# A change to a kernel

A Trainium2 kernel in raw Bass. Each change is traced through the code before it is run; then its result is given, and at the end why.

## The inputs

From the reference program:

~~~python
D_MODEL = 1024
BATCH = 1
SEQ = 512
DEPTH = 1
HEAD_DIM = 64
ROPE_DIM = HEAD_DIM // 4
ROPE_THETA = 500000.0
NORM_EPS = 1e-6
D_FF = 2816
NSA_HEADS = 8
NSA_KV_GROUPS = 2
NSA_HPG = NSA_HEADS // NSA_KV_GROUPS
CMP_BLOCK = 32
CMP_STRIDE = 16
CMP_HIDDEN = 2 * HEAD_DIM
SLC_BLOCK = 64
SLC_TOPN = 16
WIN = 512
Q_BLOCK = 128
FORCE = 1e9
DIL_PAIRS = ((128, 1), (512, 4), (2048, 16))
DIL_GROUPS = len(DIL_PAIRS)
DIL_HEADS = 4
DIL_BLOCK = 128
NSA_Q = NSA_HEADS * HEAD_DIM
NSA_KV = NSA_KV_GROUPS * HEAD_DIM
DIL_W = DIL_HEADS * HEAD_DIM
IN_SIZES = (NSA_Q, 6 * NSA_KV, 3 * NSA_HEADS, 3 * DIL_GROUPS * DIL_W, 2 * D_MODEL)
N_IN = sum(IN_SIZES)
NEG = -1e30
kernel_name = "hybrid_nsa_dilated_macaron_block"
_drawn_inputs = setup_inputs
def setup_inputs(seed: int = 0) -> dict:
    key = jax.random.key(seed)
    ks = jax.random.split(key, 20)
    f32 = jnp.float32
    def w(k, shape, fan_in):
        return jax.random.normal(k, shape, f32) * fan_in ** -0.5
    def gain(k, shape):
        return 1.0 + 0.02 * jax.random.normal(k, shape, f32)
    x = jax.random.normal(ks[0], (BATCH, SEQ, D_MODEL), f32)
    offset = jax.random.randint(ks[1], (BATCH, 1), 0, 4096, dtype=jnp.int32)
    positions = (offset + jnp.arange(SEQ, dtype=jnp.int32)[None, :]).astype(jnp.int32)
    return {
        "x": x,
        "positions": positions,
        "norm_ffn1": gain(ks[2], (DEPTH, D_MODEL)),
        "ffn1_w_in": w(ks[3], (DEPTH, D_MODEL, 2 * D_FF), D_MODEL),
        "ffn1_w_out": w(ks[4], (DEPTH, D_FF, D_MODEL), D_FF),
        "norm_mix": gain(ks[5], (DEPTH, D_MODEL)),
        "w_in": w(ks[6], (DEPTH, D_MODEL, N_IN), D_MODEL),
        "cmp_pos": 0.02 * jax.random.normal(ks[7], (DEPTH, 2, CMP_BLOCK, HEAD_DIM), f32),
        "cmp_w1": w(ks[8], (DEPTH, 2, CMP_BLOCK * HEAD_DIM, CMP_HIDDEN), CMP_BLOCK * HEAD_DIM),
        "cmp_w2": w(ks[9], (DEPTH, 2, CMP_HIDDEN, HEAD_DIM), CMP_HIDDEN),
        "w_branch_nsa": w(ks[10], (DEPTH, NSA_Q, D_MODEL), NSA_Q),
        "w_branch_dil": w(ks[11], (DEPTH, DIL_W, D_MODEL), DIL_W),
        "w_out": w(ks[12], (DEPTH, D_MODEL, D_MODEL), D_MODEL),
        "norm_ffn2": gain(ks[13], (DEPTH, D_MODEL)),
        "ffn2_w_in": w(ks[14], (DEPTH, D_MODEL, 2 * D_FF), D_MODEL),
        "ffn2_w_out": w(ks[15], (DEPTH, D_FF, D_MODEL), D_FF),
        "norm_final": gain(ks[16], (D_MODEL,)),
    }
def setup_inputs(seed=0):
    import zlib
    import numpy as np
    out = dict(_drawn_inputs(seed))
    spreads = {}
    factors = {'norm_ffn1': 6.455,
     'norm_mix': 8.0,
     'cmp_pos': 37.616,
     'norm_ffn2': 18.692,
     'norm_final': 8.163}
    for name, (base, spread) in spreads.items():
        noise = np.random.default_rng([zlib.crc32(name.encode()), seed]).standard_normal(out[name].shape)
        drawn = base * np.exp(spread * noise) if base else spread * noise
        out[name] = __import__('jax').numpy.asarray(drawn.astype(out[name].dtype))
    for name, factor in factors.items():
        out[name] = (out[name] * factor).astype(out[name].dtype)
    return out
~~~

## The kernel

This version passes the check below. Parts that the changes do not touch are left out, as marked.

~~~python
from contextlib import ExitStack
import numpy as np
import concourse.bass as bass
from concourse import mybir
ALU = mybir.AluOpType
ACT = mybir.ActivationFunctionType
AX = mybir.AxisListType
F32 = mybir.dt.float32
F32R = mybir.dt.float32r
BF16 = mybir.dt.bfloat16
I32 = mybir.dt.int32
P = 128
T = 512
D = 1024
FF = 2816
TT = T // P
# ... lines 17 to 43 left out
SLOT = 16 * P
# ... lines 45 to 71 left out
def build(nc, x, positions, norm_ffn1, ffn1_w_in, ffn1_w_out, norm_mix, w_in, cmp_pos, cmp_w1, cmp_w2,
# ... lines 73 to 75 left out
    with outer:
# ... lines 77 to 92 left out
        rstd_col = small("rstd_col", [P, TT])
# ... lines 94 to 114 left out
        xg_hi = at("xg_hi", [P, KD, T], block_at(2), F32R)
        xg_lo = at("xg_lo", [P, KD, T], block_at(4), F32R)
# ... lines 117 to 124 stand in the diff
        pu_lo = [at(f"pu_lo_{u}", [P, 4, T], block_at(b), F32R) for u, b in enumerate((11, 7))]
        scratch = at("scratch", [P, 4, T], block_at(12))
        raws = [w_raw[:, 0, 0:SLOT], w_raw[:, 1, 0:SLOT]]
        raws += [at(f"raw_{r}", [P, SLOT], block_at(12 + r))[:, :] for r in (2, 3, 4)]
# ... lines 129 to 162 left out
        ps = outer.enter_context(nc.psum_tensor("ps", [P, 8, T], F32))
        def ktiles(w):
            return w.rearrange("(k p) c -> p k c", p=P)
# ... lines 166 to 212 left out
        SEGMENTS, OPS = [], 0
        for kind, n in (("P", 0), ("U", 1), ("D", 0), ("U", 2), ("U", 3), ("D", 1), ("U", 4), ("U", 5), ("D", 2)):
            SEGMENTS.append((kind, n, OPS))
            OPS += {"P": 2, "U": 7, "D": 4}[kind]
        UNITS = 6
        assert (BASE[0] + OPS) % 2 == 0
        def first_op(kind, n):
            return next(g for k, m, g in SEGMENTS if (k, m) == (kind, n))
        def after(kind, n):
            at_ = next(i for i, seg in enumerate(SEGMENTS) if seg[:2] == (kind, n))
            return SEGMENTS[at_ + 1] if at_ + 1 < len(SEGMENTS) else None
        def before_unit(u):
            return ("D", u // 2 - 1) if u % 2 == 0 else ("U", u - 1) if u > 1 else ("P", 0)
        def cols_of(u):
            return 512 if u else 256
        def feature0(u):
# ... lines 229 to 239 stand in the diff
                return raws[4 - g]
            if kind == "U":
                return raw_of(n, OPERAND[g - g0])
            return raws[D_RAW[g - g0]][:, 0:ktiles_of(2 * n + (g - g0) % 2) * T]
        RAW_COUNT, raw_at = [0] * 5, {}
        for kind, n, g0 in SEGMENTS[1:]:
            for b, r in ((B11, 2), (B12, 3), (B22, 1), (B21, 0)) if kind == "U" else enumerate(D_RAW):
                RAW_COUNT[r] += 16
                raw_at[kind, n, b] = (r, RAW_COUNT[r])
        H1_BANKS, H2_BANKS = (0, 1, 4, 5), (2, 3, 6, 7)
        landed_at = []
        total = [0, 0]
# ... lines 252 to 287 left out
        rope_args = sem("rope_arguments_ready")
        rope_sines = sem("rope_sines_ready")
# ... lines 290 to 298 stand in the diff
            return up_sems[name], value + i * per_ffn[name]
        proj_psum = sem("projection_in_psum")
# ... lines 301 to 453 left out
        def wait_probs_t_free(eng, n):
            if n >= 2:
                eng.wait_ge(pv_psum, n - 1)
# ... lines 457 to 464 left out
                return [scratch[:, j, :] for j in range(4)]
            return [tmp_a[:, :], tmp_b[:, :], square[:, 0, :], square[:, 1, :]]
# ... lines 467 to 473 stand in the diff
            return lane(u, g, 1 if half else 3)
        def turned(u, half, g):
            return pu_hi[u % 2][:, 0:ktiles_of(u), (2 * g + half) * P:(2 * g + half + 1) * P], \
                pu_lo[u % 2][:, 0:ktiles_of(u), (2 * g + half) * P:(2 * g + half + 1) * P], \
                ps[:, 6 + g, 0:cols_of(u)].rearrange("p (k t) -> p k t", t=P)
        def op_slot_free(eng, i, g):
            if g < 2:
                if i:
                    done, value = release(N_UNITS - 2 + g)
                    eng.wait_ge(done, value)
                return
            kind, n, g0 = [seg for seg in SEGMENTS if seg[2] <= g - 2][-1]
            if kind == "P":
                eng.wait_ge(*up(i, "plain", 1 if g == 2 else 1 + TT))
            elif kind == "U":
                eng.wait_ge(*up(i, "product", 14 * (n - 1) + 2 * (g - 2 - g0) + 2))
            else:
                eng.wait_ge(*up(i, "down", 16 * n + 4 * (g - 2 - g0) + 4))
        def op_landed(eng, i, g, half):
            kind, n, g0 = [seg for seg in SEGMENTS if seg[2] <= g][-1]
            o = g - g0
            if kind == "P":
                eng.wait_ge(pair_landed[2 * o + half], 32 * (i + 1))
            elif half:
                return
# ... lines 499 to 509 stand in the diff
        def a_part(o, k, g):
            if o in sum_hi:
                return sum_hi[o][:, k, g, :], sum_lo[o][:, k, g, :]
            kt, tile = {A11: (k, 2 * g), A12: (4 + k, 2 * g), S4: (k, 2 * g + 1), A22: (4 + k, 2 * g + 1)}[o]
# ... lines 514 to 516 left out
        def sum_parts(o):
            raw = s3_raw[:, :, :, :] if o == S3 else by_half(xs, *{S1: (0, 1), S2: (0, 0), S4: (4, 0)}[o])
            if o == S4:
# ... lines 520 to 531 left out
        def load_pair(sp, i, h, wi):
            w = raws[4 - h // 2].rearrange("p (k c) -> p k c", k=4)[:, 2 * (h % 2):2 * (h % 2) + 2, :]
            for side in range(2):
                col = feature0(0) + FF * (1 - side)
                sp.dma_start(w[:, :, side * 256:side * 256 + 256],
                             ktiles(wi[0])[:, 2 * h:2 * h + 2, col:col + 256]).then_inc(pair_landed[h], 16)
        def load_x(eng, part, m0, m1, n):
            xv = x[0].rearrange("(t p) d -> p t d", p=P)
            for tt in range(0, TT, n):
                eng.dma_start(x_nat[:, tt:tt + n, m0 * P:m1 * P], xv[:, tt:tt + n, m0 * P:m1 * P]).then_inc(x_landed[part], 16)
        def load_up(sp, i, u, b, wi):
            n, k0 = cols_of(u), 4 * (b in (B21, B22))
            col = feature0(u) + FF * (b in (B11, B21))
            sp.dma_start(raw_of(u, b).rearrange("p (k c) -> p k c", k=4),
                         ktiles(wi[0])[:, k0:k0 + 4, col:col + n]).then_inc(raw_landed[raw_at["U", u, b][0]], 16)
        def down_part(i, d, o):
            return (o // 2, o % 2) if (i, d) == (1, 2) else (o % 2, o // 2)
        LAST_TILES = [(tt, h) for pair in ((0, 1), (2,), (3,)) for h in range(2) for tt in pair]
        def load_down(sp, i, d, o, wd):
            u, half = 2 * d + down_part(i, d, o)[0], down_part(i, d, o)[1]
            k0, nk = feature0(u) // P, ktiles_of(u)
            sp.dma_start(raws[D_RAW[o]][:, 0:nk * T].rearrange("p (k c) -> p k c", k=nk),
                         ktiles(wd[0])[:, k0:k0 + nk, half * T:half * T + T]).then_inc(raw_landed[D_RAW[o]], 16)
        def sync_up(sp, i, wi, wd):
# ... lines 556 to 591 stand in the diff
            return ps[:, 4 + m % 4, :]
        @block.sync
        def _(sp):
# ... lines 595 to 600 left out
            for b in (B11, B22, B21):
                load_up(sp, 0, 1, b, ffn1_w_in)
            sp.wait_ge(*up(0, "op_lo", 4))
            load_up(sp, 0, 1, B12, ffn1_w_in)
            sync_up(sp, 0, ffn1_w_in, ffn1_w_out)
            for u, (_, pieces, _) in enumerate(MU):
                if u == U_WO[2]:
                    sp.wait_ge(y_lo_ready, 6)
                    for h in range(4):
                        load_pair(sp, 1, h, ffn2_w_in)
                    load_up(sp, 1, 1, B11, ffn2_w_in)
                if u < 2:
                    sp.wait_ge(*up(0, "op_lo", 2 * (first_op("D", 2) + 2 if u else first_op("U", 5) + 7)))
                else:
                    sp.wait_ge(lo_ready, u - 1)
                load(sp, u, u % 2, pieces)
                if u == U_Q[0]:
                    sp.wait_ge(proj_read, 2)
# ... lines 619 to 624 left out
            load_up(sp, 1, 1, B22, ffn2_w_in)
            load_up(sp, 1, 1, B21, ffn2_w_in)
            sp.wait_ge(*up(1, "op_lo", 4))
            load_up(sp, 1, 1, B12, ffn2_w_in)
# ... lines 629 to 638 left out
        def pool_rope(pl, c):
# ... lines 640 to 658 left out
            nc.gpsimd.tensor_tensor(out_, a, b, ALU.add).then_inc(rope_done, 1)
# ... lines 660 to 667 left out
        def _(pl):
# ... lines 669 to 673 left out
            pl.wait_ge(*up(0, "op_lo", 2 * OPS))
# ... lines 675 to 687 left out
            pl.dma_start(gain_row[:, :, :].rearrange("p a c -> p (a c)"),
                         norm_final.rearrange("(a d) -> a d", a=1).broadcast_to([P, D])).then_inc(gain_row_landed, 16)
# ... lines 690 to 715 left out
        def act_gain(act, m):
            act.wait_ge(x_new, m + 1)
            nc.scalar.activation(xg_hi[:, m, :], xT[:, m, :], ACT.Copy, scale=gains[:, 2, m:m + 1]).then_inc(g_hi, 1)
            nc.scalar.activation(xs[:, m, :], xT[:, m, :], ACT.Copy,
                                 scale=gains[:, 2, m:m + 1]).then_inc(up_sems["xs_ready"], 1)
# ... lines 721 to 723 left out
        def act_exp(act, n):
# ... lines 725 to 728 left out
            if it[0] == "cmp":
                nc.scalar.activation(probs[:, e, :], probs[:, e, :], ACT.Exp, scale=SCALE).then_inc(exp_ready, 1)
# ... lines 731 to 746 left out
        def act_copy_probs(act, n):
# ... lines 748 to 751 left out
            if it[0] == "cmp":
                nc.scalar.activation(cmp_probs_t[:, :].rearrange("p (g k) -> p g k", g=2), ps[:, item_banks(n), :],
                                     ACT.Copy).then_inc(pt_act, 1)
            else:
                nk = width_of_item(it) if it[0] == "nsa" else T
                nc.scalar.activation(both[:, :, 0:nk], ps[:, item_banks(n), 0:nk], ACT.Copy).then_inc(pt_act, 1)
        def act_y(act, n):
# ... lines 759 to 762 left out
            nc.scalar.activation(dst, src, ACT.Copy).then_inc(y_read, 1)
# ... lines 764 to 769 left out
        def act_split_y(act, c):
            act.wait_ge(y_read, c + 1)
            act.wait_ge(scores_psum, N_NSA + CLS)
            nc.scalar.activation(y_parts[c][0][:, :], y[:, c, :], ACT.Copy).then_inc(y_hi_ready, 1)
# ... lines 774 to 795 left out
        def act_op_half(act, i, g, half):
# ... lines 797 to 800 left out
            nc.scalar.activation(w_hi[:, (BASE[i] + g) % 2, part], op_raw(g)[:, part],
                                 ACT.Copy).then_inc(up_sems["op_hi"], 1)
# ... lines 803 to 811 stand in the diff
                act.wait_ge(*up(i, "transposed", 4 * (u - 1) + 2 + g + 1))
            else:
                act.wait_ge(*up(i, "prod1" if n == 0 else "prod2", 2 * (u - 1) + g + 1))
            if u == 1 and n < 2:
# ... lines 816 to 822 stand in the diff
                act.wait_ge(*up(i, "a_lo", 4))
# ... lines 824 to 836 stand in the diff
            if o == S4:
                act.wait_ge(*up(i, "plain", 1))
            elif o == S3 and i:
                act.wait_ge(wo_psum, KD)
            elif i:
                act.wait_ge(*up(i, "nat_psum", KD))
                act.wait_ge(g_lo, 3 * KD)
            raw, hi, _ = sum_parts(o)
            nc.scalar.activation(hi, raw, ACT.Copy).then_inc(up_sems["a_hi"], 1)
        def act_plain(act, i, u, g0):
            if i:
# ... lines 848 to 851 left out
                act_std(act, 2 * i)
# ... lines 853 to 865 stand in the diff
                nc.scalar.activation(prod_lane(0, tt % 2, tt // 2), ps[:, tt, 256:512], ACT.Silu,
                                     scale=rstd_col[:, tt:tt + 1]).then_inc(up_sems["silu_plain"], 1)
        def act_unit(act, i, u, g0):
# ... lines 869 to 877 stand in the diff
            if prev is not None:
# ... lines 879 to 886 left out
            act_op(act, i, g0 + 4)
# ... lines 888 to 895 stand in the diff
            act_silu12(act, i, u, 1)
        def act_down(act, i, d, g0):
            u = 2 * d + 1
            ends = after("D", d) is None
# ... lines 900 to 904 left out
            if i == 0 and d == 1:
                act.wait_ge(rope_args, 1)
                nc.scalar.activation(sin_t[:, :], sin_t[:, :], ACT.Sin, scale=0.5).then_inc(rope_sines, 1)
# ... lines 908 to 927 left out
        def act_nat(act, i, m):
            act.wait_ge(*up(i, "nat_psum", m + 1))
            nc.scalar.activation(x_nat[:, :, m * P:m * P + P], ps[:, 6 + m % 2, :].rearrange("p (t c) -> p t c", c=P),
                                 ACT.Copy).then_inc(up_sems["nat_ready"], 1)
        def act_nat_squares(act, i, half):
            act.wait_ge(*up(i, "nat_ready", 4 * half + 4))
            for tt in range(TT):
                if half or tt:
                    act.wait_ge(*up(i, "nat_squared", 4 * half + tt))
                nc.scalar.activation(square[:, 0, :], x_nat[:, tt, half * T:half * T + T], ACT.Square,
                                     accum_out=x_sums[:, half, tt:tt + 1]).then_inc(up_sems["nat_squared"], 1)
# ... lines 939 to 949 left out
        def act_final(act):
            sums, var, std = last_stats[:, 0:8], last_stats[:, 8:12], last_stats[:, 12:16]
            for n, (tt, half) in enumerate(LAST_TILES):
# ... lines 953 to 955 left out
                if half:
# ... lines 957 to 960 left out
                    nc.scalar.activation(normed[:, tt, 0:T], x_nat[:, tt, 0:T], ACT.Copy,
                                         scale=rstd_col[:, tt:tt + 1]).then_inc(fin_act, 1)
# ... lines 963 to 1018 left out
        chain = [0]
# ... lines 1020 to 1023 left out
        V = nc.vector
        def dve_split(dve, j, half=None):
# ... lines 1026 to 1031 left out
            lo = V.tensor_tensor(w_lo[:, s, c], w_raw[:, s, c], w_hi[:, s, c].bitcast(F32), ALU.subtract)
# ... lines 1033 to 1199 left out
        def dve_split_y(dve, c):
            dve.wait_ge(y_hi_ready, c + 1)
            V.tensor_tensor(y_parts[c][1][:, :], y[:, c, :], y_parts[c][0][:, :].bitcast(F32),
                            ALU.subtract).then_inc(y_lo_ready, 1)
# ... lines 1204 to 1225 left out
        def dve_op_half(dve, i, g, half):
            part, sl = op_part(g, half), (BASE[i] + g) % 2
            dve.wait_ge(*up(i, "op_hi", 2 * g + half + 1))
            V.tensor_tensor(w_lo[:, sl, part], op_raw(g)[:, part], w_hi[:, sl, part].bitcast(F32),
                            ALU.subtract).then_inc(up_sems["op_lo"], 1)
# ... lines 1231 to 1233 left out
        def dve_diff(dve, i, u):
            for b in (B12, B22):
                r, value = raw_at["U", u, b]
                dve.wait_ge(raw_landed[r], value + i * RAW_COUNT[r])
            kind, n = before_unit(u)
            if kind == "U":
# ... lines 1240 to 1267 stand in the diff
            V.scalar_tensor_tensor(out=lane(u, g, 3), in0=lane(u, g, 3), scalar=rstd_col[:, 2 * g:2 * g + 1],
                                   in1=lane(u, g, 0), op0=ALU.mult, op1=ALU.mult).then_inc(up_sems["prod1"], 1)
        def dve_turned(dve, i, u, half, g):
            dve.wait_ge(*up(i, "p_hi", 4 * u + 2 * half + g + 1))
            hi, lo, bank = turned(u, half, g)
            V.tensor_tensor(lo, bank, hi.bitcast(F32), ALU.subtract).then_inc(up_sems["p_lo"], 1)
        def dve_sum(dve, i, o):
            n = (S3, S1, S2, S4).index(o)
# ... lines 1276 to 1283 left out
            V.tensor_tensor(out_, x, y_, op).then_inc(up_sems["sum_ready"], 1)
        def dve_sum_lo(dve, i, o):
            dve.wait_ge(*up(i, "a_hi", SUMS.index(o) + 1))
            raw, hi, lo = sum_parts(o)
            V.tensor_tensor(lo, raw, hi.bitcast(F32), ALU.subtract).then_inc(up_sems["a_lo"], 1)
        def dve_plain(dve, i, u, g0):
# ... lines 1290 to 1303 left out
            if i:
                for o in SUMS[1:]:
                    dve_sum_lo(dve, i, o)
            for tt in range(TT):
                dve.wait_ge(*up(i, "silu_plain", tt + 1))
                out_ = prod_lane(0, tt % 2, tt // 2)
                V.scalar_tensor_tensor(out=out_, in0=ps[:, tt, 0:256], scalar=rstd_col[:, tt:tt + 1], in1=out_,
                                       op0=ALU.mult, op1=ALU.mult).then_inc(up_sems["prod2" if tt % 2 else "prod1"], 1)
            if i == 0:
# ... lines 1313 to 1319 stand in the diff
                dve_v21(dve, i, prev, 1)
            dve_op(dve, i, g0 + 1)
            if u == 1 and i == 0:
                for o in SUMS[1:]:
                    dve_sum_lo(dve, i, o)
# ... lines 1325 to 1369 stand in the diff
        def dve_add(dve, i, d, half, tt):
            if (i, d) == (1, 2):
                dve.wait_ge(*up(i, "down", 16 * d + 8 + LAST_TILES.index((tt, half)) + 1))
            else:
                dve.wait_ge(*up(i, "down", 16 * d + 4 * (2 * half + 1) + tt + 1))
# ... lines 1375 to 1379 left out
            V.scalar_tensor_tensor(out=x_nat[:, tt, cols], in0=ps[:, (H2_BANKS if half and (i, d) == (1, 2) else H1_BANKS)[tt], :], scalar=0.5, in1=x_nat[:, tt, cols],
                                   op0=ALU.mult, op1=ALU.add).then_inc(up_sems["added"], 1)
# ... lines 1382 to 1419 left out
        def dve_operands(dve, i):
            for m in range(KD):
                dve.wait_ge(wo_psum, m + 1)
                V.tensor_tensor(xT[:, m, :], ps[:, wo_bank(m), :], xT[:, m, :], ALU.add).then_inc(x_new, 1)
# ... lines 1424 to 1428 left out
        def dve_final(dve):
            sums, var, std, inv, t = (last_stats[:, a:a + n] for a, n in ((0, 8), (8, 4), (12, 4), (16, 4), (20, 4)))
            dve.wait_ge(gain_row_landed, 16)
            for n, (tt, half) in enumerate(LAST_TILES):
# ... lines 1433 to 1439 left out
                V.scalar_tensor_tensor(out=var[:, c], in0=sums[:, 4 + tt:4 + tt + 1], scalar=1.0 / D, in1=sums[:, c],
                                       op0=ALU.mult, op1=ALU.add).then_inc(fin_var, 1)
# ... lines 1442 to 1451 left out
        def _(dve):
# ... lines 1453 to 1502 left out
            for m in range(KD):
# ... lines 1504 to 1514 left out
                V.tensor_tensor(merged[m][1][:, :], ga, merged[m][0][:, :].bitcast(F32),
                                ALU.subtract).then_inc(m_lo, 1)
# ... lines 1517 to 1530 left out
        def three_pass(out, pairs, before=None, first=True, final=True):
# ... lines 1532 to 1550 left out
        def two_products(out, sl, before, low=None):
# ... lines 1552 to 1579 left out
        def pe_op_ready(pe, i, g, half):
            pe.wait_ge(*up(i, "op_lo", 2 * g + half + 1))
        def pe_turn(pe, i, u, half):
            for g in range(2):
                pe.wait_ge(*up(i, "prod2" if half else "prod1", 2 * u + g + 1))
# ... lines 1585 to 1590 left out
                for k in range(ktiles_of(u)):
                    last = nc.tensor.transpose(ps[:, 6 + g, k * P:k * P + P], prod_lane(u, half, g)[:, k * P:k * P + P], ident)
# ... lines 1593 to 1621 stand in the diff
                pe.wait_ge(x_new, 4)
            for k in range(KD):
# ... lines 1624 to 1632 left out
                if k == KD - 1:
                    pe.wait_ge(g_lo, KD * norm + KD)
                    for tt in range(TT):
# ... lines 1636 to 1638 left out
                        mm(ps[:, tt, :], xg_lo[:, k, tokens], wh, start=False, stop=True).then_inc(up_sems["plain"], 1)
# ... lines 1640 to 1647 left out
                if k == 3:
                    last.then_inc(up_sems["plain"], 1)
                if i == 0 and k == KD - 2:
                    pe_other_gains(pe)
        def pe_unit(pe, i, u, g0):
            n = cols_of(u)
            for o in range(7):
                sl = (BASE[i] + g0 + o) % 2
                if u == 1 and o in SUMS:
# ... lines 1657 to 1669 stand in the diff
                    last.then_inc(up_sems["product"], 1)
                if u % 2 and o < 2:
                    pe_turn(pe, i, u - 1, o)
        def pe_down_tile(pe, i, d, g0, o, tt, bank, start, stop):
            sl, part = (BASE[i] + g0 + o) % 2, 2 * d + down_part(i, d, o)[0]
            nk = ktiles_of(part)
            for k in range(nk):
                if tt == 0 and k % (nk // 2) == 0:
                    pe_op_ready(pe, i, g0 + o, k // (nk // 2))
                ph, pl = (p[part % 2][:, k, tt * P:tt * P + P] for p in (pu_hi, pu_lo))
                wh, wl = (w[:, sl, k * T:k * T + T] for w in (w_hi, w_lo))
                mm(bank, ph, wh, start=(k == 0 and start), stop=False)
                mm(bank, ph, wl, start=False, stop=False)
                last = mm(bank, pl, wh, start=False, stop=(stop and k == nk - 1))
            last.then_inc(up_sems["down"], 1)
        def pe_down(pe, i, d, g0):
# ... lines 1686 to 1688 left out
            for o in range(2 if ends_all else 4):
                if not ends_all and o == 1:
# ... lines 1691 to 1703 stand in the diff
                    pe_down_tile(pe, i, d, g0, o, tt, bank, ends_all or o % 2 == 0, not ends_all and o % 2 == 1)
                    if o == 0 and tt in ((1, 2) if d == 0 else (0, 2)):
# ... lines 1706 to 1716 left out
        def pe_turn_x(pe, m0):
            for m in range(m0, m0 + 4):
                if m == 0:
                    pe.wait_ge(*up(0, "v21", 2 * (UNITS - 1)))
# ... lines 1721 to 1725 left out
        def pe_nat(pe, i, m):
# ... lines 1727 to 1731 left out
            last.then_inc(up_sems["nat_psum"], 1)
        def pe_chunk(pe, c, part=(0, KD)):
            kind, u, i, name = CH[c]
            sl = u % 2
            bank = ps[:, bank_of(c), :]
# ... lines 1737 to 1909 left out
        def _(pe):
# ... lines 1911 to 1993 left out
            for k in range(KD):
                pe.wait_ge(m_lo, k + 1)
                for m in range(2):
                    last = three_pass(ps[:, m, :], [(wtile(sl, k * 256 + m * P), part_of(merged[k]))],
                                      first=k == 0, final=k == KD - 1)
# ... lines 1999 to 2021 left out
        args.append(nc.dram_tensor(name, a.shape, mybir.dt.from_np(a.dtype), kind="ExternalInput").ap())
# ... lines 2023 to 2031 left out
~~~

## The check

Each version is built for the chip and then run in the instruction-level simulator with its race detector on. The run must end, and the outputs must be finite and agree with the reference within bounds. A version can fail by a data race, a semaphore race, a deadlock, NaN or inf, wrong values, a read of memory that it has not written, or a refusal by the build. The simulator fills memory that was never written with NaN and refuses most reads of bytes that still belong to an earlier tile.

## Change 1, to the kernel above

~~~diff
--- before.py
+++ after.py
@@ -117,8 +117,8 @@
         xs = at("xs", [P, KD, T], block_at(10))
         x_nat = at("x_nat", [P, TT, D], block_at(8))
         normed = at("normed", [P, TT, D], block_at(2))
-        A11, S3, A12, S1, S4, S2, A22 = range(7)
-        SUMS = (S3, S1, S4, S2)
+        A11, S3, A12, S2, S1, S4, A22 = range(7)
+        SUMS = (S3, S2, S1, S4)
         sum_hi = {o: at(f"sum_hi_{o}", [P, 4, 2, P], block_at(b), F32R) for o, b in ((S3, 13), (S1, 1), (S2, 0))}
         sum_lo = {o: at(f"sum_lo_{o}", [P, 4, 2, P], block_at(b, 1), F32R) for o, b in ((S3, 13), (S1, 1), (S2, 0))}
         pu_hi = [at(f"pu_hi_{u}", [P, 4, T], block_at(b), F32R) for u, b in enumerate((10, 6))]
@@ -229,11 +229,11 @@
             return 512 * (u - 1) if u else 5 * 512
         def ktiles_of(u):
             return cols_of(u) // P
-        B11, B12, B21, B22, B_DIFF, B_MINUS = range(6)
+        B11, B12, B21, B22, B_DIFF, B_T2 = range(6)
         def raw_of(u, b):
-            return raws[{B11: 2, B12: 3, B22: 1, B21: 0, B_DIFF: 4, B_MINUS: 2}[b]]
-        OPERAND = (B11, B_DIFF, B21, B12, B22, B_MINUS, B21)
-        D_RAW = (3, 1, 2, 4)
+            return raws[{B11: 2, B12: 3, B22: 1, B21: 0, B_DIFF: 4, B_T2: 2}[b]]
+        OPERAND = (B11, B_DIFF, B21, B_T2, B12, B22, B21)
+        D_RAW = (4, 2, 3, 1)
         def op_raw(g):
             kind, n, g0 = [seg for seg in SEGMENTS if seg[2] <= g][-1]
             if kind == "P":
@@ -290,9 +290,8 @@
         raw_landed = [sem(f"ffn_raw_landed_{r}") for r in range(5)]
         pair_landed = [sem(f"ffn_first_weights_landed_{h}") for h in range(4)]
         per_ffn = {"xs_ready": KD, "sum_ready": 4, "a_hi": 4, "a_lo": 4, "nat_psum": 0, "nat_ready": 0, "nat_squared": TT,
-                   "plain": 1 + TT, "silu_plain": TT, "minus": 5, "diff": 5, "t1_ready": 5, "t2_ready": 5, "t4_ready": 5,
-                   "op_hi": 2 * OPS, "op_lo": 2 * OPS, "product": 70, "down": 48, "chain_copied": 30, "v11": 10, "w7": 10,
-                   "w5": 10, "e1": 10, "u12": 10, "y": 10, "v21": 10, "silu12": 10, "silu22": 10, "prod1": 12, "prod2": 12,
+                   "plain": 1 + TT, "silu_plain": TT, "diff": 5, "t1_ready": 5, "t2_ready": 5, "t4_ready": 5,
+                   "op_hi": 2 * OPS, "op_lo": 2 * OPS, "product": 70, "down": 48, "chain_copied": 30, "v11": 10, "c22": 10, "v21": 10, "silu12": 10, "silu22": 10, "prod1": 12, "prod2": 12,
                    "transposed": 24, "p_hi": 24, "p_lo": 24, "added": 24}
         up_sems = {n: sem(f"up_{n}") for n in per_ffn}
         def up(i, name, value):
@@ -467,7 +466,7 @@
         def lane(u, g, j):
             return lanes(g)[j][:, 0:cols_of(u)]
         def up_bank(kind, g, u):
-            return ps[:, {"chain": 0, "first": 2, "second": 4}[kind] + g, 0:cols_of(u)]
+            return ps[:, {"x": 0, "z": 2, "y": 4}[kind] + g, 0:cols_of(u)]
         def prod_lane(u, half, g):
             if u == 0:
                 return lanes(g)[3][:, half * 256:half * 256 + 256]
@@ -499,11 +498,11 @@
             elif kind == "D":
                 r, value = raw_at[kind, n, o]
                 eng.wait_ge(raw_landed[r], value + i * RAW_COUNT[r])
-            elif o in (0, 2, 4):
+            elif o in (0, 2, 5):
                 r, value = raw_at[kind, n, OPERAND[o]]
                 eng.wait_ge(raw_landed[r], value + i * RAW_COUNT[r])
             else:
-                eng.wait_ge(*up(i, {1: "diff", 3: "t1_ready", 5: "t2_ready", 6: "t4_ready"}[o], n))
+                eng.wait_ge(*up(i, {1: "diff", 3: "t2_ready", 4: "t1_ready", 6: "t4_ready"}[o], n))
         def op_part(g, half):
             w = op_raw(g).shape[1] // 2
             return slice(half * w, (half + 1) * w)
@@ -556,36 +555,36 @@
             for kind, n, g in SEGMENTS[2:]:
                 if kind == "D":
                     u, g0 = 2 * n + 1, first_op("U", 2 * n + 1)
+                    sp.wait_ge(*up(i, "t2_ready", u))
+                    load_down(sp, i, n, 0, wd)
                     sp.wait_ge(*up(i, "op_lo", 2 * (g0 + 4)))
-                    load_down(sp, i, n, 0, wd)
+                    sp.wait_ge(*up(i, "t4_ready", u))
+                    load_down(sp, i, n, 1, wd)
                     sp.wait_ge(*up(i, "op_lo", 2 * (g0 + 5)))
-                    load_down(sp, i, n, 1, wd)
-                    sp.wait_ge(*up(i, "t2_ready", u))
+                    load_down(sp, i, n, 2, wd)
+                    sp.wait_ge(*up(i, "op_lo", 2 * (g0 + 6)))
                     load_down(sp, i, n, 3, wd)
-                    sp.wait_ge(*up(i, "op_lo", 2 * (g0 + 6)))
-                    sp.wait_ge(*up(i, "t4_ready", u))
-                    load_down(sp, i, n, 2, wd)
                 elif before_unit(n)[0] == "U":
                     g0 = first_op("U", n - 1)
                     sp.wait_ge(*up(i, "op_lo", 2 * (g0 + 4)))
-                    load_up(sp, i, n, B12, wi)
-                    sp.wait_ge(*up(i, "op_lo", 2 * (g0 + 5)))
-                    load_up(sp, i, n, B22, wi)
-                    sp.wait_ge(*up(i, "op_lo", 2 * (g0 + 6)))
                     sp.wait_ge(*up(i, "t4_ready", n - 1))
                     load_up(sp, i, n, B11, wi)
+                    sp.wait_ge(*up(i, "op_lo", 2 * (g0 + 5)))
+                    load_up(sp, i, n, B12, wi)
+                    sp.wait_ge(*up(i, "op_lo", 2 * (g0 + 6)))
+                    load_up(sp, i, n, B22, wi)
                     sp.wait_ge(*up(i, "op_lo", 2 * (g0 + 7)))
                     load_up(sp, i, n, B21, wi)
                 else:
                     gd = first_op(*before_unit(n))
                     sp.wait_ge(*up(i, "op_lo", 2 * gd))
                     load_up(sp, i, n, B21, wi)
-                    sp.wait_ge(*up(i, "op_lo", 2 * (gd + 1)))
+                    sp.wait_ge(*up(i, "op_lo", 2 * (gd + 2)))
+                    load_up(sp, i, n, B11, wi)
+                    sp.wait_ge(*up(i, "op_lo", 2 * (gd + 3)))
                     load_up(sp, i, n, B12, wi)
-                    sp.wait_ge(*up(i, "op_lo", 2 * (gd + 2)))
+                    sp.wait_ge(*up(i, "op_lo", 2 * (gd + 4)))
                     load_up(sp, i, n, B22, wi)
-                    sp.wait_ge(*up(i, "op_lo", 2 * (gd + 3)))
-                    load_up(sp, i, n, B11, wi)
         def turned_bank(m):
             return ps[:, (2, 3, 6, 7, 4, 5, 6, 7)[m], :]
         def x_bank(m):
@@ -803,9 +802,6 @@
         def act_op(act, i, g):
             for half in range(2):
                 act_op_half(act, i, g, half)
-        def act_minus(act, i, u):
-            act.wait_ge(*up(i, "op_lo", 2 * (first_op("U", u) + 1)))
-            nc.scalar.activation(raw_of(u, B_MINUS), raw_of(u, B11), ACT.Copy, scale=-1.0).then_inc(up_sems["minus"], 1)
         def act_chain(act, i, u, n, g):
             act.wait_ge(*up(i, "product", 14 * (u - 1) + 2 * (0, 1, 3)[n] + g + 1))
             if n == 1:
@@ -816,7 +812,7 @@
                 act.wait_ge(*up(i, "a_lo", 1))
             elif u == 1:
                 act.wait_ge(*up(i, "nat_squared", 8 if i else TT))
-            nc.scalar.activation(lane(u, g, n), up_bank("chain", g, u), ACT.Copy).then_inc(up_sems["chain_copied"], 1)
+            nc.scalar.activation(lane(u, g, n), up_bank("y" if n == 1 else "x", g, u), ACT.Copy).then_inc(up_sems["chain_copied"], 1)
         def act_turned(act, i, u, half, g):
             act.wait_ge(*up(i, "transposed", 4 * u + 2 * half + g + 1))
             if u == 0:
@@ -824,13 +820,13 @@
             hi, _, bank = turned(u, half, g)
             nc.scalar.activation(hi, bank, ACT.Copy).then_inc(up_sems["p_hi"], 1)
         def act_silu22(act, i, u, g):
-            act.wait_ge(*up(i, "product", 14 * (u - 1) + 10 + g + 1))
-            act.wait_ge(*up(i, "w5", 2 * (u - 1) + g + 1))
-            nc.scalar.activation(lane(u, g, 2), up_bank("chain", g, u), ACT.Silu,
+            act.wait_ge(*up(i, "c22", 2 * (u - 1) + g + 1))
+            nc.scalar.activation(lane(u, g, 1), lane(u, g, 1), ACT.Silu,
                                  scale=rstd_col[:, 2 * g + 1:2 * g + 2]).then_inc(up_sems["silu22"], 1)
         def act_silu12(act, i, u, g):
-            act.wait_ge(*up(i, "u12", 2 * (u - 1) + g + 1))
-            nc.scalar.activation(lane(u, g, 0), lane(u, g, 0), ACT.Silu,
+            act.wait_ge(*up(i, "product", 14 * (u - 1) + 10 + g + 1))
+            act.wait_ge(*up(i, "v11", 2 * (u - 1) + g + 1))
+            nc.scalar.activation(lane(u, g, 0), up_bank("x", g, u), ACT.Silu,
                                  scale=rstd_col[:, 2 * g:2 * g + 1]).then_inc(up_sems["silu12"], 1)
         def act_sum(act, i, o):
             act.wait_ge(*up(i, "sum_ready", (S3, S1, S2, S4).index(o) + 1))
@@ -853,13 +849,11 @@
                 nc.scalar.activation(warm[:, :], ones[:, 0:1], ACT.Silu)
             act_sum(act, i, S3)
             act_op(act, i, 2)
-            act_sum(act, i, S1)
             if i == 0:
                 act_std(act, 0)
                 nc.scalar.activation(warm[:, :], ones[:, 0:1], ACT.Silu)
-            if i:
-                act_sum(act, i, S4)
-                act_sum(act, i, S2)
+            for o in SUMS[1:] if i else ():
+                act_sum(act, i, o)
             act.wait_ge(rstd_ready, 2 * i + 1)
             for tt in range(TT):
                 act.wait_ge(*up(i, "plain", 2 + tt))
@@ -869,9 +863,8 @@
             prev = u - 1 if u % 2 else None
             act_op(act, i, g0 + 1)
             if u == 1 and i == 0:
-                act_sum(act, i, S4)
-                act_sum(act, i, S2)
-            act_minus(act, i, u)
+                for o in SUMS[1:]:
+                    act_sum(act, i, o)
             act_chain(act, i, u, 0, 0)
             act_chain(act, i, u, 0, 1)
             act_op(act, i, g0 + 2)
@@ -888,8 +881,8 @@
             act_chain(act, i, u, 2, 0)
             act_chain(act, i, u, 2, 1)
             act_op(act, i, g0 + 5)
+            act_silu22(act, i, u, 0)
             act_op(act, i, g0 + 6)
-            act_silu22(act, i, u, 0)
             act_silu22(act, i, u, 1)
             act_silu12(act, i, u, 0)
             act_op(act, i, g0 + 7)
@@ -1240,28 +1233,41 @@
                 dve.wait_ge(*up(i, "t2_ready", n))
                 dve.wait_ge(*up(i, "op_lo", 2 * (first_op("U", n) + 2)))
             else:
-                dve.wait_ge(*up(i, "op_lo", 2 if kind == "P" else 2 * first_op("U", u)))
+                dve.wait_ge(*up(i, "op_lo", 2 if kind == "P" else 2 * (first_op("D", n) + 1)))
             V.tensor_tensor(raw_of(u, B_DIFF), raw_of(u, B12), raw_of(u, B22), ALU.subtract).then_inc(up_sems["diff"], 1)
+        def dve_t2(dve, i, u):
+            dve.wait_ge(*up(i, "diff", u))
+            dve.wait_ge(*up(i, "op_lo", 2 * (first_op("U", u) + 1)))
+            V.tensor_tensor(raw_of(u, B_T2), raw_of(u, B_DIFF), raw_of(u, B11), ALU.subtract).then_inc(up_sems["t2_ready"], 1)
         def dve_t1(dve, i, u):
-            dve.wait_ge(*up(i, "minus", u))
-            dve.wait_ge(*up(i, "diff", u))
-            V.tensor_tensor(raw_of(u, B12), raw_of(u, B12), raw_of(u, B_MINUS), ALU.add).then_inc(up_sems["t1_ready"], 1)
-        def dve_t2(dve, i, u):
-            dve.wait_ge(*up(i, "t1_ready", u))
-            V.tensor_tensor(raw_of(u, B_MINUS), raw_of(u, B_MINUS), raw_of(u, B_DIFF), ALU.add).then_inc(up_sems["t2_ready"], 1)
+            dve.wait_ge(*up(i, "t2_ready", u))
+            V.tensor_tensor(raw_of(u, B12), raw_of(u, B_T2), raw_of(u, B22), ALU.add).then_inc(up_sems["t1_ready"], 1)
         def dve_t4(dve, i, u):
             dve.wait_ge(*up(i, "t2_ready", u))
+            dve.wait_ge(*up(i, "t1_ready", u))
             dve.wait_ge(*up(i, "op_lo", 2 * (first_op("U", u) + 3)))
-            V.tensor_tensor(raw_of(u, B21), raw_of(u, B21), raw_of(u, B_MINUS), ALU.add).then_inc(up_sems["t4_ready"], 1)
+            V.tensor_tensor(raw_of(u, B21), raw_of(u, B21), raw_of(u, B_T2), ALU.add).then_inc(up_sems["t4_ready"], 1)
+        def dve_v11(dve, i, u, g):
+            n = u - 1
+            dve.wait_ge(*up(i, "product", 14 * n + 4 + g + 1))
+            dve.wait_ge(*up(i, "chain_copied", 6 * n + g + 1))
+            dve.wait_ge(*up(i, "transposed", 4 * n + 2 + g + 1 if u == 1 else 4 * n + g + 1))
+            V.tensor_tensor(lane(u, g, 3), up_bank("z", g, u), lane(u, g, 0), ALU.add).then_inc(up_sems["v11"], 1)
+        def dve_c22(dve, i, u, g):
+            n = u - 1
+            dve.wait_ge(*up(i, "product", 14 * n + 8 + g + 1))
+            dve.wait_ge(*up(i, "chain_copied", 6 * n + 2 + g + 1))
+            V.tensor_tensor(lane(u, g, 1), up_bank("x", g, u), lane(u, g, 1), ALU.add).then_inc(up_sems["c22"], 1)
         def dve_v21(dve, i, u, g):
-            dve.wait_ge(*up(i, "product", 14 * (u - 1) + 12 + g + 1))
-            dve.wait_ge(*up(i, "y", 2 * (u - 1) + g + 1))
-            V.tensor_tensor(lane(u, g, 1), up_bank("first", g, u), lane(u, g, 1), ALU.add).then_inc(up_sems["v21"], 1)
+            n = u - 1
+            dve.wait_ge(*up(i, "product", 14 * n + 12 + g + 1))
+            dve.wait_ge(*up(i, "chain_copied", 6 * n + 4 + g + 1))
+            V.tensor_tensor(lane(u, g, 2), up_bank("y", g, u), lane(u, g, 2), ALU.add).then_inc(up_sems["v21"], 1)
         def dve_prod2(dve, i, u, g):
             dve.wait_ge(*up(i, "v21", 2 * (u - 1) + g + 1))
             dve.wait_ge(*up(i, "silu22", 2 * (u - 1) + g + 1))
-            V.scalar_tensor_tensor(out=lane(u, g, 1), in0=lane(u, g, 1), scalar=rstd_col[:, 2 * g + 1:2 * g + 2],
-                                   in1=lane(u, g, 2), op0=ALU.mult, op1=ALU.mult).then_inc(up_sems["prod2"], 1)
+            V.scalar_tensor_tensor(out=lane(u, g, 1), in0=lane(u, g, 2), scalar=rstd_col[:, 2 * g + 1:2 * g + 2],
+                                   in1=lane(u, g, 1), op0=ALU.mult, op1=ALU.mult).then_inc(up_sems["prod2"], 1)
         def dve_prod1(dve, i, u, g):
             dve.wait_ge(*up(i, "silu12", 2 * (u - 1) + g + 1))
             dve.wait_ge(*up(i, "v11", 2 * (u - 1) + g + 1))
@@ -1313,7 +1319,6 @@
                 dve_sum(dve, i, S2)
                 dve_sum(dve, i, S4)
         def dve_unit(dve, i, u, g0):
-            n = u - 1
             prev = u - 1 if u % 2 else None
             if prev:
                 dve_v21(dve, i, prev, 0)
@@ -1325,45 +1330,26 @@
             if prev:
                 dve_prod2(dve, i, prev, 0)
                 dve_prod2(dve, i, prev, 1)
-            dve_t1(dve, i, u)
+            dve_t2(dve, i, u)
             dve_op(dve, i, g0 + 2)
             if prev is not None:
                 for g in range(2):
                     dve_turned(dve, i, prev, 0, g)
+            dve_t1(dve, i, u)
             dve_op(dve, i, g0 + 3)
-            dve_t2(dve, i, u)
             if prev is not None:
                 for g in range(2):
                     dve_turned(dve, i, prev, 1, g)
             for g in range(2):
-                dve.wait_ge(*up(i, "product", 14 * n + 4 + g + 1))
-                dve.wait_ge(*up(i, "chain_copied", 6 * n + g + 1))
-                dve.wait_ge(*up(i, "transposed", 4 * (u - 1) + 2 + g + 1 if u == 1 else 4 * (u - 1) + g + 1))
-                V.tensor_tensor(lane(u, g, 3), up_bank("first", g, u), lane(u, g, 0), ALU.add).then_inc(up_sems["v11"], 1)
+                dve_v11(dve, i, u, g)
             dve_op(dve, i, g0 + 4)
             dve_t4(dve, i, u)
-            for g in range(2):
-                dve.wait_ge(*up(i, "chain_copied", 6 * n + 2 + g + 1))
-                dve.wait_ge(*up(i, "v11", 2 * n + g + 1))
-                V.tensor_tensor(lane(u, g, 0), lane(u, g, 0), lane(u, g, 1), ALU.subtract).then_inc(up_sems["w7"], 1)
             dve_op(dve, i, g0 + 5)
             for g in range(2):
-                dve.wait_ge(*up(i, "chain_copied", 6 * n + 4 + g + 1))
-                dve.wait_ge(*up(i, "w7", 2 * n + g + 1))
-                V.tensor_tensor(lane(u, g, 1), lane(u, g, 1), lane(u, g, 2), ALU.subtract).then_inc(up_sems["w5"], 1)
-            for g in range(2):
-                dve.wait_ge(*up(i, "product", 14 * n + 8 + g + 1))
-                dve.wait_ge(*up(i, "w7", 2 * n + g + 1))
-                V.tensor_tensor(lane(u, g, 0), up_bank("second", g, u), lane(u, g, 0), ALU.add).then_inc(up_sems["e1"], 1)
+                dve_c22(dve, i, u, g)
             dve_op(dve, i, g0 + 6)
             if u % 2 == 0:
                 dve_diff(dve, i, u + 1)
-            for g in range(2):
-                dve.wait_ge(*up(i, "silu22", 2 * n + g + 1))
-                dve.wait_ge(*up(i, "e1", 2 * n + g + 1))
-                V.tensor_tensor(lane(u, g, 0), up_bank("chain", g, u), lane(u, g, 0), ALU.add).then_inc(up_sems["u12"], 1)
-                dve.wait_ge(*up(i, "w5", 2 * n + g + 1))
-                V.tensor_tensor(lane(u, g, 1), up_bank("chain", g, u), lane(u, g, 1), ALU.add).then_inc(up_sems["y"], 1)
             dve_op(dve, i, g0 + 7)
             dve_prod1(dve, i, u, 0)
             dve_prod1(dve, i, u, 1)
@@ -1593,29 +1579,29 @@
                 last.then_inc(up_sems["transposed"], 1)
         def pe_bank_free(pe, i, u, o, g):
             n, (kind, was) = u - 1, before_unit(u)
-            if o in (1, 3, 5):
-                pe.wait_ge(*up(i, "chain_copied", 6 * n + {1: 0, 3: 2, 5: 4}[o] + g + 1))
-            elif o == 0:
+            if o == 0:
                 if kind == "P":
                     pe.wait_ge(*up(i, "prod2" if g else "prod1", 1))
                 elif kind == "D":
                     pe.wait_ge(*up(i, "added", 8 * was + 4 + g + 1))
                 else:
-                    pe.wait_ge(*up(i, "y", 2 * (n - 1) + g + 1))
-            elif o == 2:
-                if kind == "P":
-                    pe.wait_ge(*up(i, "prod2" if g else "prod1", 2))
-                else:
-                    pe.wait_ge(*up(i, "v21", 2 * (n - 1) + g + 1))
-            elif o == 4:
+                    pe.wait_ge(*up(i, "silu12", 2 * (n - 1) + g + 1))
+            elif o == 1:
                 if kind == "P":
                     pe.wait_ge(*((x_new, KD) if i else up(i, "xs_ready", KD)))
                 elif kind == "D":
                     pe.wait_ge(*up(i, "added", 8 * was + 6 + g + 1))
                 else:
-                    pe.wait_ge(*up(i, "e1", 2 * (n - 1) + g + 1))
+                    pe.wait_ge(*up(i, "v21", 2 * (n - 1) + g + 1))
+            elif o == 2:
+                if kind == "P":
+                    pe.wait_ge(*up(i, "prod2" if g else "prod1", 2))
+                else:
+                    pe.wait_ge(*up(i, "v11", 2 * (n - 1) + g + 1))
+            elif o == 5:
+                pe.wait_ge(*up(i, "c22", 2 * n + g + 1))
             else:
-                pe.wait_ge(*up(i, "v11", 2 * n + g + 1))
+                pe.wait_ge(*up(i, "chain_copied", 6 * n + {3: 0, 4: 4, 6: 2}[o] + g + 1))
         def pe_plain(pe, i, u, g0):
             norm = 2 * i
             if i:
@@ -1657,13 +1643,13 @@
                     pe.wait_ge(*up(i, "a_lo", SUMS.index(o) + 1))
                 for g in range(2):
                     pe_bank_free(pe, i, u, o, g)
-                    bank = up_bank("first" if o in (2, 6) else "second" if o == 4 else "chain", g, u)
+                    bank = up_bank("z" if o == 2 else "y" if o in (1, 6) else "x", g, u)
                     for k in range(4):
                         if g == 0 and k % 2 == 0:
                             pe_op_ready(pe, i, g0 + o, k // 2)
                         wh, wl = (w[:, sl, k * n:k * n + n] for w in (w_hi, w_lo))
                         ah, al = a_part(o, k, g)
-                        goes_on = o in (1, 3, 5)
+                        goes_on = o > 2
                         mm(bank, ah, wh, start=(k == 0 and not goes_on), stop=False, skip_group_check=goes_on)
                         mm(bank, ah, wl, start=False, stop=False, skip_group_check=goes_on)
                         last = mm(bank, al, wh, start=False, stop=(k == 3), skip_group_check=goes_on)
@@ -1691,13 +1677,13 @@
                     pe.wait_ge(*up(i, "p_lo", 4 * (u + 1)))
                 for tt in range(TT):
                     if o == 0 and tt < 2:
-                        pe.wait_ge(*up(i, "y", 2 * (u - 1) + tt + 1))
+                        pe.wait_ge(*up(i, "silu12", 2 * (u - 1) + tt + 1))
                     elif o == 0:
-                        pe.wait_ge(*up(i, "e1", 2 * (u - 1) + tt - 1))
+                        pe.wait_ge(*up(i, "v21", 2 * (u - 1) + tt - 1))
                     elif o == 2:
                         pe.wait_ge(*up(i, "added", 8 * d + tt + 1))
                     elif ends_all and tt < 2:
-                        pe.wait_ge(*up(i, "v21", 2 * (u - 1) + tt + 1))
+                        pe.wait_ge(*up(i, "v11", 2 * (u - 1) + tt + 1))
                     elif ends_all:
                         pe.wait_ge(*up(i, "p_lo", 4 * u + 2 + tt - 1))
                     bank = ps[:, (H2_BANKS if ends_all and o else H1_BANKS)[tt], :]
~~~

### Trace

1. The hunks in order.
 - Sums: `A11, S3, A12, S2, S1, S4, A22`, and `SUMS` follows.
 - Raw slots: `B_MINUS` becomes `B_T2` (raw 2). `OPERAND` is reordered. `D_RAW` goes from (3, 1, 2, 4) to (4, 2, 3, 1).
 - Semaphores: `minus`, `w7`, `w5`, `e1`, `u12`, `y` go and `c22` comes.
 - `up_bank`: x = banks 0,1; z = 2,3; y = 4,5.
 - `op_landed`: new operand waits.
 - `sync_up`: new load order and waits.
 - ACT: `act_minus` removed; `act_chain` now reads y for n == 1, else x; silu and sum calls moved.
 - DVE: `dve_diff`, `dve_t2`, `dve_t1`, `dve_t4`, `dve_v11`, `dve_c22`, `dve_v21`, `dve_prod2` and the order in `dve_unit`.
 - PE: `pe_bank_free`, bank choice, `goes_on = o > 2`, the `pe_down` waits.

2. Is the algebra intact? Write X7 = S3·DIFF and X6 = S2·T2. T2 was -B11 + DIFF and is now DIFF - B11, the same. T1 is T2 + B22 = B12 - B11, as before. T4 = B21 + T2 is unchanged. The old C22 was P1+X7+P5+X6, C12 was P1+X6+P5+P3, C21 was P1+X7+X6+X4. Now x holds P1, then +X6 (o3), +P5 (o4), +P3 (o5), which ends as C12. y holds X7, then +X4 (o6). `c22` takes x after o4 plus lane 1 (X7), giving C22. `v21` takes y plus lane 2 (P1+X6), giving C21. `v11` is z + lane 0. The values agree.

3. Do accumulation bits survive? Bank y starts at o1 with `start` at k=0 and resumes at o6 without it. Between them the printed PE writes go to banks 0,1, 2,3 and, for turns, 6,7. The Trainium skill says that a first matmul in that bank and quadrant clears bits, and none of these writes falls in banks 4,5, so o6 adds.

4. PSUM reuse, u=1 (n=0), g=0. o3 waits `chain_copied` 1, the lane 0 copy. o4 waits 5, the lane 2 copy. o5 waits `c22` 1. o6 waits `chain_copied` 3, the lane 1 copy of y. For u=3 (n=2), o0 waits `silu12` 3, o1 `v21` 3 and o2 `v11` 3, each the last reader in unit 2. After a D, o0 and o1 wait `added` 8·was+5 and +7, banks 0 and 4 of `H1_BANKS`. Every last reader is named.

5. Could the queues lock? ACT runs op g0+5, `act_silu22` g=0, op g0+6. The silu waits `c22`, which DVE issues after `dve_op(g0+5)` and which needs product o4. Product o4 needs op g0+4 and the lane 2 copy, both earlier on ACT. `act_silu12` needs product o5, which needs c22 and op g0+5. Nothing circles back. `pe_down` at o=0, tt=2 now waits `v21`. `dve_down` is left out, but the half-1 turn after tt=2 needs `prod2` and hence v21 before tile 3, while any `down`-based slot wait for D's third op needs tile 3; v21 therefore precedes it.

6. `dve_diff` after a D needs B22 landed, and SP now loads B22 only after `op_lo` 2·(gd+4). Can DVE wait here before producing that? The old diff waited `2 * first_op("U", u)`, which is also 2·(gd+4), on DVE's own increments. The unprinted call, which this diff leaves in place, must therefore stand after D's fourth split. No cycle.

7. Raw 4 under D: SP waits `t2_ready` u, then `load_down(..., 0)` fills raw 4. Raw 4 is also read by the splits of op o1, whose `op_lo` SP does not wait for. DVE issues `dve_op(g0+1)` before `dve_t2`, and that split waited for ACT's `op_hi`. The Trainium skill's VectorE page has the next op start only when the pipe is empty, absent-wait hazards there being stale reads after writes; its queue is strict FIFO. Completion of t2 thus follows these reads.

8. The other loads inside a FFN. D o1 to raw 2 waits `op_lo` for o3 and `t4_ready`, both readers of T2, with t1 behind t4. D o2 to raw 3 waits the o4 split. D o3 to raw 1 waits the o5 split. Next U: B21 waits gd, B11 waits gd+2 (D o1, raw 2), B12 waits gd+3 (D o2, raw 3), B22 waits gd+4 (D o3, raw 1). All match the new `D_RAW`.

9. Who else writes those slots after the last D of FFN 0? `raws = [w_raw[:, 0, 0:SLOT], w_raw[:, 1, 0:SLOT]]`, so raw 0 and raw 1 are the two `w_raw` slots that the mixer weights use. In the SP block, after `sync_up(sp, 0, ...)`, u=0 waits `first_op("U", 5) + 7` and u=1 waits `op_lo` `2 * (first_op("D", 2) + 2)`, then `load(sp, u, u % 2, pieces)` fills slot 1. The diff leaves this loop alone.

10. With numbers: the ops count P 0, U1 2, D0 9, U2 13, U3 20, D1 27, U4 31, U5 38, D2 45, OPS 49. For u=1 the wait is `op_lo` 94: ops 45 and 46 are split. Formerly raw 1 held D o1 (op 46), so 94 freed it. Now `D_RAW[3]` is 1: raw 1 holds D o3, op 48, with `op_lo` values 97 and 98. Nothing printed makes SP wait past 94 before this load.

11. What happens at the slot? SP issued `load_down(0, 2, 3)` into raw 1 after `op_lo` 2·(38+6) = 88. At 94 it issues a mixer-weight DMA into the same `w_raw` slot 1. ACT's `op_hi` 97, 98 and DVE's `op_lo` 97, 98 read raw 1 for op 48 later: op 48 needs the `w_hi` slot of op 46, so `down` 16·2+4·1+4 = 40 first, which is well after 94. Reads and the DMA write are unordered. The first DMA's landing is not waited for by SP either. The body of `load` is left out; the printed wait is the one that guards the raw slot.

12. Slot 0 for u=0: `op_lo` 90 covers B21's T4 split (op 44), and D uses no raw 0. That place holds.

13. Weighing: banks, lanes and algebra hold. The stale wait of step 10 leaves two accesses to `w_raw` slot 1 unordered on every schedule. Wrong down-projection weights would follow as values, but the race detector should speak first. The forecast is a data race between the mixer load for u=1 and the fourth operand of D2 in FFN 0.

Verdict before the run: it fails with a data race (chance of passing: 4 in 100).

### Result

The version failed with a data race.

~~~text
RaceCondition: Single-core race (core 0)
WRITE(w_raw_65) without proper synchronization with prior op WRITE(w_raw_65) that updates ffn_raw_landed_1 to 128, but this WRITE only waited on ffn_raw_landed_1 >= 112. Both are SDMA packets (numbered per (queue, engine) ring, over the whole run, in the order their producers registered them): prior is packets on HWDGE queue of SP (qSPDynamicHW) engines 0,1,2,3,4,5,6,7,8,9,10,11,12,13,14,15 (#45 on engine 0); current is packets on HWDGE queue of SP (qSPDynamicHW) engines 0,1,2,3,4,5,6,7,8,9,10,11,12,13,14,15 (#48 on engine 0): same ring (engine 0), but no packet from #45 up to (not including)  [cut]
Prior Instruction I-215 :  SP DMACopy wait:S[up_op_lo]>=88 out=[dt.float32@w_raw_65_set+2240:[[4480, 128], [512, 4], [1, 512]]] in=[dt.float32@in_ffn1_w_out_set+2097664:[[1024, 128], [131072, 4], [1, 512]]] queue=qSPDynamicHW mode=Copy oob_is_err=True cce_op=AluOpType.bypass single_packet=False ant_dge_precooked=True  update:S[ffn_raw_landed_1]+=16
Current Instruction I-220 :  SP DMACopy wait:S[up_op_lo]>=94 out=[dt.float32@w_raw_65_set+2240:[[4480, 128], [128, 8], [1, 128]]] in=[dt.float32@in_w_in_set+768:[[5656, 128], [723968, 8], [1, 128]]] queue=qSPDynamicHW mode=Copy oob_is_err=True cce_op=AluOpType.bypass single_packet=False ant_dge_precooked=True  update:S[weights_landed_1]+=16
~~~

## Trying a fix

Step 10 found it: I-220 is the u=1 mixer load at `op_lo` 94, and I-215 is D2's fourth operand, raising `ffn_raw_landed_1` to 128. The repair must wait for that operand's split, `2 * (45 + 4)` = 98, which also implies its landing.

~~~diff
--- before.py
+++ after.py
@@ -610,5 +610,5 @@
                     load_up(sp, 1, 1, B11, ffn2_w_in)
                 if u < 2:
-                    sp.wait_ge(*up(0, "op_lo", 2 * (first_op("D", 2) + 2 if u else first_op("U", 5) + 7)))
+                    sp.wait_ge(*up(0, "op_lo", 2 * (first_op("D", 2) + 4 if u else first_op("U", 5) + 7)))
                 else:
                     sp.wait_ge(lo_ready, u - 1)
~~~

At `op_lo` 98 both halves of op 48 are split, after ACT read raw 1 and after the landing count reached 128, so the slot is free. The total 98 equals `2 * OPS`, hence reachable, and D2's splits should not need the u=1 mixer weights. Slot 0 at 90 still holds. The remaining risk is a second fault in the FFN 1 pass, whose lines are partly left out; its banks, slots and counts look consistent where printed. Chance of passing: 86 in 100.

The patched version passed the check.

The pass confirms the cause. The patch cures it: 98 is the count at which op 48 leaves raw 1. It gives up the overlap of the u=1 mixer load with the last two splits. No other printed wait needs the same mending. That 98 implies the landing rests on the left-out call of `op_landed`; the patched version was not run on a chip.

## Why change 1 failed

The rule that decides the case is in the message and the Trainium skill's DMA page: sharing a queue does not order two DMAs' writes, and only the full completion count shows that the data has landed. Before the change, the last down operand in `w_raw` slot 1 was the second of D2, so the mixer loop's wait for that operand's split protected the slot.

On a chip the change could do harm: op 48's reads come after the mixer load is issued, so w_in data can already lie there (not run).

The trace in hindsight. The forecast was right. Steps 9 to 11 decided it, and step 11 also named the pair reported, in "The first DMA's landing is not waited for by SP either". Step 7 is false in "has the next op start only when the pipe is empty": the VectorE page adds that a next op that is not held starts earlier. The patched version keeps that raw 4 load and passed, which settles only the simulator. Step 8's "with t1 behind t4" is loosely put: it holds if read as t1 being covered by `t4_ready`, because `dve_t4` waits `t1_ready`, and not if read as t1 running later. Steps 5 and 6 rested on left-out lines, `dve_down` and the call of `dve_diff`; the pass shows no deadlock there.

To carry over. When a table that assigns operands to buffer slots is permuted, recompute every wait that frees those slots, including an unchanged loop that reaches the same memory under another name, for the last operand now held there.
